# A change to a kernel

A Trainium2 kernel in raw Bass. Each change is traced through the code before it is run; then its result is given, and at the end why.

## The inputs

From the reference program:

~~~python
D_MODEL = 2048
BATCH = 1
SEQ = 256
DEPTH = 1
D_MIX = D_MODEL
SSM_WIDTH = D_MIX // 2
SSM_GROUP = 16
SSM_GROUPS = SSM_WIDTH // SSM_GROUP
SSM_STATE = 64
NSA_WIDTH = D_MIX - SSM_WIDTH
HEAD_DIM = 64
NSA_HEADS = NSA_WIDTH // HEAD_DIM
KV_HEADS = 4
Q_PER_KV = NSA_HEADS // KV_HEADS
KV_WIDTH = KV_HEADS * HEAD_DIM
CMP_BLOCK = 32
CMP_STRIDE = 16
CMP_HIDDEN = 256
SLC_BLOCK = 64
SLC_TOPK = 16
WINDOW = 512
Q_BLOCK = 128
SLC_Q_BLOCK = 64
REL_BUCKETS = 32
REL_MAX_DIST = 128
D_FF = 4 * D_MODEL
EPS = 1e-6
NEG = -1e30
FORCED_SCORE = 1e4
D_IN = SSM_WIDTH + NSA_WIDTH + 6 * KV_WIDTH + 3 * NSA_HEADS
kernel_name = "hymba_s5_nsa_hybrid_block"
~~~

The reference program's inputs, by name, type and shape:

~~~text
x: float32 [1, 256, 2048]
norm1_w: float32 [1, 2048]
w_in: float32 [1, 2048, 3632]
ssm_a_re: float32 [1, 64, 64]
ssm_a_im: float32 [1, 64, 64]
ssm_log_dt: float32 [1, 64]
ssm_b_re: float32 [1, 64, 64, 16]
ssm_b_im: float32 [1, 64, 64, 16]
ssm_c_re: float32 [1, 64, 16, 64]
ssm_c_im: float32 [1, 64, 16, 64]
ssm_d: float32 [1, 64, 16]
w_glu: float32 [1, 1024, 1024]
b_glu: float32 [1, 1024]
pe_ck: float32 [1, 32, 64]
w_ck1: float32 [1, 2048, 256]
w_ck2: float32 [1, 256, 64]
pe_cv: float32 [1, 32, 64]
w_cv1: float32 [1, 2048, 256]
w_cv2: float32 [1, 256, 64]
w_out: float32 [1, 2048, 2048]
norm2_w: float32 [1, 2048]
w_up: float32 [1, 2048, 8192]
w_down: float32 [1, 8192, 2048]
rel_table: float32 [32, 16]
norm_f_w: float32 [2048]
~~~

## The kernel

This version passes the check below. Parts that the changes do not touch are left out, as marked.

~~~python
import math
from contextlib import ExitStack
import numpy as np
import concourse.bass as bass
from concourse import mybir
SEQ, D = 256, 2048
TILES = SEQ // 128
KT = D // 128
HEADS, HD, KV = 16, 64, 4
D_IN = 3632
N_CMP, CMP_PAD = 15, 16
D_FF = 4 * D
FF_HALF = D_FF // 2
PAIRS, OCTETS = 32, 8
BUCKETS, MAX_DIST = 32, 128
EPS = 1e-6
NEG = -1e30
MAGIC = 12582912.0
TWO_PI_DOWN = 6.283185
INV_2PI = 1.0 / (2.0 * math.pi)
C1, C2 = 6.28125, 0.001934051513671875
C3 = 2.0 * math.pi - C1 - C2
PACK = {}
# ... lines 24 to 29 left out
PACK_W = _at
BIAS_W = 384
DIST_W = 768
def hybrid_layer(nc, x, w_in, w_glu, w_out, w_up, w_down, w_ck1, w_cv1, nf, params, bc, buckets, out):
    fp32, f32r = mybir.dt.float32, mybir.dt.float32r
    ACT, ALU, AX = mybir.ActivationFunctionType, mybir.AluOpType, mybir.AxisListType
    x_v = x.rearrange("(t p) n -> p t n", p=128)
    out_v = out.rearrange("(t p) n -> p t n", p=128)
    BIAS_PITCH = 128 * (BIAS_W + 1)
    bias_dram = nc.dram_tensor("bias_rows", [HEADS, BIAS_PITCH], fp32, kind="Internal").ap()
    IN_CHUNKS = [0, 1, 4, 2, 3, 5, 6]
    STREAM = []
    def four(kind, c):
        STREAM.extend((kind, c, g) for g in range(4))
# ... lines 44 to 61 left out
    SLOTS = 4
    def width(s):
        return KT * 48 if STREAM[s][0] == "gate" else 2048
    ctx = ExitStack()
    with ctx:
        BASE = 16512
        K = 1024
        def at(name, shape, dt, off):
            return nc.alloc_sbuf_tensor_at(name, shape, dt, offset=BASE + int(off * K))
        def sem(name):
            return ctx.enter_context(nc.semaphore(name))
# ... lines 73 to 75 left out
        AH = at("act_hi", [128, KT, 256], f32r, 48)
        AL = at("act_lo", [128, KT, 256], f32r, 64)
        X = at("x_rows", [128, TILES, D], fp32, 80)
# ... lines 79 to 85 left out
        BL = at("b_T", [128, OCTETS, 2, 128], fp32, 96)
        CL = at("c_blocks", [128, 2, PAIRS, 32], fp32, 104)
        CS = [at(f"cos_sin{i}", [128, 2, 2, 256], fp32, 112 + 4 * i) for i in range(2)]
# ... lines 89 to 91 left out
        uT = at("u_T", [128, OCTETS, 256], fp32, 124)
# ... lines 93 to 103 left out
        def small(name, shape):
            nonlocal o
            n = 4 * int(np.prod(shape[1:]))
            n = (n + 31) // 32 * 32
            t = at(name, shape, fp32, o)
            o += n / K
            return t
# ... lines 111 to 120 left out
        BD = at("b_blocks", [128, 2, PAIRS, 32], fp32, 172)
        bias = at("bias_neg", [128, HEADS, 256], fp32, 164)
        biasc = at("bias_cmp_neg", [128, TILES, HEADS, CMP_PAD], fp32, 180)
        M = at("rot_prod", [128, 2, 2, 256], fp32, 182)
        W = at("rot_in", [128, 2, 256], fp32, 186)
        Z = [at(f"scan{i}", [128, 2, 256], fp32, 188 + 2 * i) for i in range(2)]
        N = [at(f"back_prod{i}", [128, 2, 2, 256], fp32, 192 + 4 * i) for i in range(2)]
        S = [at(f"state{i}", [128, 2, 256], fp32, 200 + 2 * i) for i in range(2)]
        T = [at(f"o_scaled{i}", [128, 2, TILES, HD], fp32, 204 + i) for i in range(2)]
        ZH = at("z_hi", [128, OCTETS, 256], f32r, 182)
        ZL = at("z_lo", [128, OCTETS, 256], f32r, 190)
# ... lines 132 to 140 left out
        MH = at("mlp_hi", [128, 32, 256], f32r, 96)
        ML = at("mlp_lo", [128, 32, 256], f32r, 128)
        RT = [at(f"relu{i}", [128, 4, 256], fp32, 164 + 4 * i) for i in range(2)]
        SQ = [at(f"squared{i}", [128, 4, 256], fp32, 172 + 4 * i) for i in range(2)]
        NF = at("norm_f", [128, D], fp32, 182)
        junk_mlp = at("junk_mlp", [128, 512], fp32, 164)
        def P(name):
            return par[:, PACK[name][0]:PACK[name][1]]
        ident = P("ident")
        tv = P("tv")
        G = [ctx.enter_context(nc.psum_tensor(f"gemm{i}", [128, 2, 512], fp32)) for i in range(2)]
        BU = [ctx.enter_context(nc.psum_tensor(f"bu{i}", [128, 2, 256], fp32)) for i in range(2)]
        OB = ctx.enter_context(nc.psum_tensor("o_bank", [128, 512], fp32))
        YB = ctx.enter_context(nc.psum_tensor("y_bank", [128, 512], fp32))
        hid_ps = OB[0:64, :]
        TB = [BU[0][:, :, :].rearrange("p a b -> p (a b)"), BU[1][:, :, :].rearrange("p a b -> p (a b)"),
# ... lines 157 to 159 left out
        CMP_O = [G[0][:, 0, :], G[0][:, 1, :], OB[:, :], G[0][:, 0, :]]
# ... lines 161 to 164 left out
        hi_ready, lo_ready, piece_used = sem("hi_ready"), sem("lo_ready"), sem("piece_used")
# ... lines 166 to 178 left out
        bu_done, ssm_prod, ssm_rot, ssm_scan, ssm_back, ssm_state, y_done, y_out = (sem(n) for n in (
            "bu_done", "ssm_prod", "ssm_rot", "ssm_scan", "ssm_back", "ssm_state", "y_done", "y_out"))
# ... lines 181 to 183 left out
        cmp_logits, cmp_step, cmp_exp, cmp_T, cmp_T_out, cmp_o, cmp_o_out = (sem(n) for n in (
            "cmp_logits", "cmp_step", "cmp_exp", "cmp_T", "cmp_T_out", "cmp_o", "cmp_o_out"))
        qk_done, lg_ready, exp_ready, pT_done, pT_out, pv_done = (sem(n) for n in (
            "qk_done", "lg_ready", "exp_ready", "pT_done", "pT_out", "pv_done"))
        al_step, o_scaled, y_added = sem("al_step"), sem("o_scaled_done"), sem("y_added")
        yt_done, yt_hi, yt_lo = sem("yt_done"), sem("yt_hi"), sem("yt_lo")
        z_ready, z_hi, z_lo = sem("z_ready"), sem("z_hi_done"), sem("z_lo_done")
        sg_ready, mix_ready, mix_hi, mix_lo = (sem(n) for n in ("sg_ready", "mix_ready", "mix_hi", "mix_lo"))
        x_added = sem("x_added")
# ... lines 193 to 195 left out
        STEPS = []
        def pair_slot(k):
            if k % 2 == 0 and k // 2 + 1 < PAIRS // 2:
                STEPS.append(("tab", k // 2 + 1))
            if k % 2 == 1 and k // 2 + 1 < PAIRS // 2:
                STEPS.append(("trig", k // 2 + 1))
            if k + 1 < PAIRS:
                STEPS.append(("bu", k + 1))
            if k < PAIRS:
                STEPS.append(("rot", k))
                STEPS.append(("back", k))
            if 1 <= k <= PAIRS:
                STEPS.append(("state", k - 1))
            if k >= 2 and k - 2 < PAIRS:
                STEPS.append(("y", k - 2))
        slots = iter(range(PAIRS + 2))
        PROD = [("in", c) for c in range(5)] + [("gate", 0), ("in", 5), ("in", 6)]
        prod_no = {p: i for i, p in enumerate(PROD)}
        AFTER = {("in", 0, 0): [("coef_trig", 0)], ("in", 0, 1): [("coef", 0)], ("in", 0, 2): [("c_blocks", 0)],
                 ("in", 0, 3): [("b_blocks", 0), ("tab", 0), ("b_T", 0)],
                 }
        SLOT_END = {("in", 4, 0): [("hidden", 0), ("hid_T", 0)],
                    ("in", 4, 1): [("hid_T_out", 0), ("cmp_kv", 0)], ("in", 4, 2): [("cmp_kv_out", 0)],
                    ("gate", 0, 0): [("cmp_l", 0)], ("in", 5, 0): [("cmp_l_out", 0), ("cmp_l", 1)],
                    ("in", 5, 1): [("cmp_l_out", 1), ("cmp_min", 0)],
                    ("in", 5, 2): [("cmp_exp", 0), ("cmp_p", 0)],
                    ("in", 6, 0): [("cmp_T", 0)],
                    ("in", 6, 1): [("cmp_T_out", 0), ("cmp_o", 0), ("cmp_o", 1), ("cmp_o", 2)],
                    ("in", 6, 2): [("cmp_o_out", 0), ("cmp_o_out", 1), ("cmp_o_out", 2), ("cmp_o", 3)],
                    ("in", 6, 3): [("cmp_o_out", 3)]}
        pending = None
        for s, (kind, c, g) in enumerate(STREAM):
            if kind == "glu":
                break
            STEPS.append(("piece", s))
            if kind != "cmp" and pending is not None:
                STEPS.append(("evac", pending))
                if pending == 0:
                    STEPS.append(("trig", 0))
                    STEPS.append(("bu", 0))
                if pending == 2:
# ... lines 237 to 244 left out
                    pair_slot(k)
            STEPS.extend(SLOT_END.get((kind, c, g), []))
        STEPS.append(("evac", pending))
        for k in slots:
            pair_slot(k)
        G0, O0 = first_piece[("glu", 0)], first_piece[("out", 0)]
        STEPS.append(("qk", 0))
        STEPS.append(("z", 0))
        for h in range(1, HEADS + 2):
            if h < HEADS:
                STEPS.append(("qk", h))
            if h == HEADS:
                STEPS.append(("piece", O0))
            if h <= HEADS:
                STEPS.append(("pT", h - 1))
            if h == HEADS + 1:
                STEPS.append(("piece", O0 + 1))
            if h >= 2:
                STEPS.append(("pv", h - 2))
            if h >= 5 and h % 2 == 1:
                STEPS.append(("yT", (h - 5) // 2))
            if 2 <= h < 6:
                STEPS.append(("piece", G0 + h - 2))
            if h in (4, 6):
                STEPS.append(("glu_gate", (h - 4) // 2))
            if h in (5, 7):
                STEPS.append(("glu_mix", (h - 5) // 2))
        STEPS.append(("piece", O0 + 2))
        STEPS.append(("yT", 7))
        STEPS.append(("piece", O0 + 3))
        for s in range(O0 + 4, O0 + 16):
            STEPS.append(("piece", s))
            if (s - O0) % 4 == 0:
                STEPS.append(("add", (s - O0) // 4 - 1))
        STEPS.append(("add", 3))
        EVAC = {0: (u_ready, 2), 1: (u_ready, 4), 2: (kc_ready, 4), 3: (q_ready, 2), 4: (q_ready, 4),
                5: (gate_ready, 1), 6: (kv_ready, 5), 7: (kv_ready, 10)}
        block = ctx.enter_context(nc.Block())
        def compress_layout(copy, b, half):
            v = b[64 * half:64 * half + 64, :, :].rearrange("p a (m t q) -> p (a m) t q", m=2, q=2)
            for par_ in range(2):
                copy(kcat[64 * par_:64 * par_ + 64, 0:1024].rearrange("p (k h t) -> p k h t", h=2, t=128)[:, :, half, :],
                     v[:, :, :, par_], kc_ready)
        def key_layout(copy, b, a, half):
            for to in range(2):
                copy(kdup[a][64 * to:64 * to + 64, half::2, :],
                     b[64 * half:64 * half + 64, 0, :].rearrange("p (m t) -> p m t", m=2), kv_ready)
        @block.sync
        def _(sp):
# ... lines 294 to 297 left out
            def source(kind, c, g):
                if kind == "in":
                    n = IN_CHUNKS[c]
                    return w_in[g * 512:(g + 1) * 512, n * 512:(n + 1) * 512].rearrange("(k p) n -> p k n", p=128)
                if kind == "gate":
                    return w_in[:, 3584:D_IN].rearrange("(k p) n -> p k n", p=128)
                if kind == "cmp":
                    w = (w_ck1, w_cv1)[c]
                    return w[g * 1024:(g + 1) * 1024, :].rearrange("(k p) n -> p k n", p=128)
                w = w_glu if kind == "glu" else w_out
                return w[g * 512:(g + 1) * 512, c * 512:(c + 1) * 512].rearrange("(k p) n -> p k n", p=128)
            def load_piece(s):
                kind, c, g = STREAM[s]
                src = source(kind, c, g)
                if s >= SLOTS:
                    sp.wait_ge(piece_used, s - SLOTS + 1)
                n = src.shape[1] * src.shape[2]
                dst = raw[s % SLOTS][:, 0:n].rearrange("p (k n) -> p k n", n=src.shape[2])
                sp.dma_start(dst, src).then_inc(piece_in[s % SLOTS], 16)
# ... lines 317 to 356 left out
        def _(pool):
            pool.memset(CL[:, :, :, :], 0.0).then_inc(zeroed, 1)
            pool.memset(BD[:, :, :, :], 0.0).then_inc(zeroed, 1)
            pool.memset(hidk[:, :, :, :], 0.0).then_inc(zeroed, 1)
            pool.memset(kcat[:, 1024:1032], 0.0).then_inc(pads, 1)
            pool.memset(hidv[:, :, :, :, :], 0.0).then_inc(hidv_zero, 1)
            pool.wait_ge(bc_in, 16)
            pool.wait_ge(coef_step, COEF_N)
            for i, (cc, bb) in enumerate(((10, 0), (11, 1), (10, 1), (11, 0))):
                pool.tensor_tensor(bprod[:, i, :, :], bcr[:, bb, :, :],
                                   coef[:, cc, :].unsqueeze(2).to_broadcast([128, PAIRS, 16]),
                                   ALU.mult).then_inc(b_prod, 1)
            def table_turns(h):
                n = 5 * h
                if h >= 1:
                    pool.wait_ge(tab_trig, 3 * h)
                for j in range(2):
                    f = st[:, 1, 2 * h + j:2 * h + j + 1]
                    pool.tensor_scalar(turn[:, j, :], tv, f, 0.0, ALU.mult, ALU.add).then_inc(tab_work, 1)
                pool.wait_ge(tab_work, n + 2)
                pool.tensor_scalar(whole[:, :, :], turn[:, :, :], 1.0, MAGIC, ALU.mult, ALU.add).then_inc(tab_work, 1)
                pool.wait_ge(tab_work, n + 3)
                pool.tensor_scalar(whole[:, :, :], whole[:, :, :], -MAGIC, 1.0, ALU.add, ALU.mult).then_inc(tab_work, 1)
                pool.wait_ge(tab_work, n + 4)
                pool.tensor_tensor(turn[:, :, :], turn[:, :, :], whole[:, :, :], ALU.subtract).then_inc(tab_work, 1)
            def back_products(k):
                pool.wait_ge(ssm_scan, 2 * k + 2)
                if k == 0:
                    pool.wait_ge(bias_out, 16)
                    pool.wait_ge(bias_mm, 2)
                if k >= 2:
                    pool.wait_ge(ssm_state, 2 * (k - 1))
                cs = CS[(k // 2) % 2]
                for i in range(2):
                    pool.tensor_tensor(N[k % 2][:, i, :, :], Z[k % 2][:, :, :],
                                       cs[:, i, k % 2, :].unsqueeze(1).to_broadcast([128, 2, 256]),
                                       ALU.mult).then_inc(ssm_back, 1)
            for step, i in STEPS:
                if step == "tab":
                    table_turns(i)
                elif step == "back":
                    back_products(i)
                elif step == "c_blocks":
                    pool.wait_ge(h_tr, KT // 2)
                    pool.memset(vblk[:, :, :], 0.0).then_inc(cmp_zeroed, 1)
                    pool.memset(pcmp[:, :, :], 0.0).then_inc(cmp_zeroed, 1)
                elif step == "pv":
                    h = i
                    for a in range(2):
                        pool.wait_ge(o_scaled, h + 1)
                        if a:
                            pool.wait_ge(y_added, 2 * h + 1)
                        y = ynsa[:, :, h * HD:(h + 1) * HD]
                        if h == 0 and a == 0:
                            pool.wait_ge(cmp_o_out, 4)
                        pool.tensor_tensor(y, y, T[h % 2][:, a, :, :], ALU.add).then_inc(y_added, 1)
        @block.scalar
        def _(act):
# ... lines 415 to 419 left out
            def square_sum(junk_, v, part):
                nc.scalar.activation(junk_, v, ACT.Square, accum_out=part).then_inc(ss_ready, 1)
            def load_root(n):
                nc.scalar.activation(spare[:, n:n + 1], eps_ap, ACT.Sqrt).then_inc(root_loaded, 1)
            def root(n):
                act.wait_ge(sum_ready, n + 1)
                nc.scalar.activation(rs[:, 1, :], rs[:, 0, :], ACT.Sqrt, scale=1.0 / D,
                                     bias=eps_ap).then_inc(std_ready, 1)
            def h_transposed(n, gain):
                for kp in range(KT // 2):
                    act.wait_ge(h_tr, 8 * n + kp + 1)
                    for j in range(2):
                        k = 2 * kp + j
                        nc.scalar.activation(AH[:, k, :], TB[kp % 4][:, j * 256:(j + 1) * 256], ACT.Copy,
                                             scale=gain[:, k:k + 1]).then_inc(h_hi, 1)
            def split_hi(s, no, slot_value):
                slot = s % SLOTS
                act.wait_ge(piece_in[slot], slot_value)
                if no >= 2:
                    act.wait_ge(piece_used, used_before(no - 2))
                n = width(s)
                nc.scalar.activation(whi[no % 2][:, 0:n], raw[slot][:, 0:n], ACT.Copy).then_inc(hi_ready, 1)
            split_piece = [s for s in range(N0) if is_split[s]]
            def used_before(no):
                return split_piece[no] + 1
# ... lines 445 to 449 left out
            act.wait_ge(bias_mm, 1)
            nc.scalar.activation(brow[:, :], G[0][0:HEADS, 0, 0:BIAS_W], ACT.Copy, scale=-1.0).then_inc(bias_row_ready, 1)
            act.wait_ge(bias_row_ready, 1)
            act.dma_start(bass.AP(bias_dram.tensor, 0, [[BIAS_PITCH, HEADS], [BIAS_W + 1, 128], [1, BIAS_W]]),
                          brow[:, :].unsqueeze(1).to_broadcast([HEADS, 128, BIAS_W])).then_inc(bias_out, 16)
            for j in range(2):
                act.wait_ge(x_in[2 * j], 16)
# ... lines 457 to 464 left out
            def evac(g):
                b = G[g % 2]
                kind, c = PROD[g]
                s_last = first_piece[(kind, c)] + (0 if kind == "gate" else 3)
                act.wait_ge(piece_used, s_last + 1)
                if kind == "gate":
                    nc.scalar.activation(gates[:, :, :], b[:, :, 0:48], ACT.Sigmoid).then_inc(gate_ready, 1)
# ... lines 472 to 487 left out
            def act_copy(dst, src, signal):
                nc.scalar.activation(dst, src, ACT.Copy).then_inc(signal, 1)
            def table_trig(h):
                act.wait_ge(tab_work, 5 * h + 5)
                if h >= 2:
                    act.wait_ge(ssm_back, 4 * (h - 1))
                cs = CS[h % 2]
                nc.scalar.activation(cs[:, 1, :, :], turn[:, :, :], ACT.Sin, scale=TWO_PI_DOWN).then_inc(tab_trig, 1)
                nc.scalar.activation(whole[:, :, :], turn[:, :, :], ACT.Abs).then_inc(tab_trig, 1)
                act.wait_ge(tab_trig, 3 * h + 2)
                nc.scalar.activation(cs[:, 0, :, :], whole[:, :, :], ACT.Sin, scale=-TWO_PI_DOWN,
                                     bias=half_pi_ap).then_inc(tab_trig, 1)
            for step, i in STEPS:
                if step == "piece":
                    if is_split[i]:
                        split_hi(i, split_no[i], 16 * (i // SLOTS + 1))
                elif step == "evac":
                    evac(i)
                elif step == "trig":
                    table_trig(i)
# ... lines 508 to 520 left out
                elif step == "hidden":
                    act.wait_ge(piece_used, first_piece[("cmp", 1)] + 2)
                    nc.scalar.activation(hrow[:, :], hid_ps, ACT.Gelu_apprx_tanh).then_inc(hrow_ready, 1)
                elif step == "hid_T_out":
                    act.wait_ge(hid_T, 1)
# ... lines 526 to 545 left out
                        nc.scalar.activation(pcT[:, 4 * t:4 * t + 4, :], G[0][:, t, :].rearrange("p (k q) -> p k q", q=128),
                                             ACT.Copy).then_inc(cmp_T_out, 1)
                elif step == "cmp_o_out":
                    act.wait_ge(cmp_o, i + 1)
                    nc.scalar.activation(ynsa[:, i // 2, 512 * (i % 2):512 * (i % 2) + 512], CMP_O[i],
                                         ACT.Copy).then_inc(cmp_o_out, 1)
                elif step == "z":
                    act.wait_ge(y_out, OCTETS)
                    for j in range(4):
                        v = uT[:, 2 * j:2 * j + 2, :]
                        nc.scalar.activation(v, v, ACT.Gelu_apprx_tanh).then_inc(z_ready, 1)
                    for j in range(4):
                        act.wait_ge(z_ready, j + 1)
                        nc.scalar.activation(ZH[:, 2 * j:2 * j + 2, :], uT[:, 2 * j:2 * j + 2, :], ACT.Copy).then_inc(z_hi, 1)
                elif step == "glu_gate":
                    c = i
                    act.wait_ge(piece_used, G0 + 2 * c + 2)
                    for m in range(4):
                        n = 4 * c + m
                        nc.scalar.activation(mixv[c][:, m, :], G[1][:, m // 2, (m % 2) * 256:(m % 2 + 1) * 256],
                                             ACT.Sigmoid, bias=P("bglu")[:, n:n + 1]).then_inc(sg_ready, 1)
                elif step == "glu_mix":
                    c = i
# ... lines 569 to 573 left out
                elif step == "add":
                    for t in range(TILES):
                        act.wait_ge(x_added, 2 * i + t + 1)
                        act.wait_ge(ss_ready, 2 + 2 * i + t)
                        square_sum(junk[0][:, 0:512], X[:, t, 512 * i:512 * i + 512], parts[:, t, i:i + 1])
                elif step == "qk":
                    h = i
                    for a in range(2):
                        for t in (1, 0):
                            j = 4 * h + 2 * a + (1 - t)
                            act.wait_ge(lg_ready, j + 1)
                            if h >= 2 and a == 0 and t == 1:
                                act.wait_ge(pT_done, 2 * (h - 1))
# ... lines 587 to 600 left out
            def mlp_split(i, base, j, per):
                s = base + j
                no = SP0 + (base - N0) + j
                slot = s % SLOTS
                act.wait_ge(piece_in[slot], i * (4 * per) + 16 * (s // SLOTS + 1))
                act.wait_ge(piece_used, i * per + (s - 1))
                nc.scalar.activation(whi[no % 2][:, :], raw[slot][:, :], ACT.Copy).then_inc(hi_ready, 1)
            def last_sums(c):
                for t in range(TILES):
                    act.wait_ge(x_added, 16 + 2 * c + t + 1)
                    act.wait_ge(ss_ready, 10 + 2 * c + t)
                    square_sum(junk_mlp[:, :], X[:, t, 512 * c:512 * c + 512], parts[:, t, c:c + 1])
            def relu(i, f, c, per):
                act.wait_ge(piece_used, i * (4 * per) + (N0 + 64 * f + 4 * c + 4))
                if f or c > 0:
                    act.wait_ge(sq_ready, i * per + max(8 * f + c - 1, 1))
                nc.scalar.activation(RT[c % 2][:, :, :].rearrange("p m t -> p (m t)"),
                                     G[c % 2][:, :, :].rearrange("p a n -> p (a n)"),
                                     ACT.Relu).then_inc(relu_ready, 1)
            def squared_hi(i, f, c, per, dst):
                act.wait_ge(sq_ready, i * per + (8 * f + c + 1))
                if f and isinstance(i, int) and c == 0:
                    act.wait_ge(piece_used, N0 + 64)
                nc.scalar.activation(dst, SQ[c % 2][:, :, :], ACT.Copy).then_inc(mlp_hi, 1)
# ... lines 625 to 668 left out
        def _(dve):
            V = nc.vector
# ... lines 671 to 673 left out
            def link(ins):
                n[0] += 1
                ins.then_inc(coef_step, 1)
                dve.wait_ge(coef_step, n[0])
# ... lines 678 to 692 left out
            def row_scales(k, n_parts):
                V.tensor_reduce(out=rs[:, 0, :], in_=parts[:, :, 0:n_parts], axis=AX.X, op=ALU.add).then_inc(sum_ready, 1)
                dve.wait_ge(std_ready, k + 1)
                V.reciprocal(rs[:, 1, :], rs[:, 1, :]).then_inc(rinv_ready, 1)
                dve.wait_ge(rinv_ready, k + 1)
                if k < 2:
                    for t in range(TILES):
                        V.tensor_scalar(diag[:, t, :], ident, rs[:, 1, t:t + 1], None, ALU.mult).then_inc(diag_ready, 1)
            def h_transposed(k, gain):
                for kt in range(KT):
                    kp = kt // 2
                    dve.wait_ge(h_hi, 16 * k + 2 * kp + 2)
                    V.scalar_tensor_tensor(out=AL[:, kt, :], in0=TB[kp % 4][:, (kt % 2) * 256:(kt % 2 + 1) * 256],
                                           scalar=gain[:, kt:kt + 1], in1=AH[:, kt, :].bitcast(fp32), op0=ALU.mult,
                                           op1=ALU.subtract).then_inc(h_lo, 1)
# ... lines 708 to 734 left out
            def c_in_blocks():
                dve.wait_ge(zeroed, 4)
                dve.wait_ge(bc_in, 16)
                for half in range(2):
                    p = slice(64 * half, 64 * half + 64)
                    w = slice(16 * half, 16 * half + 16)
                    V.tensor_copy(CL[p, 0, :, w], bcr[p, 2, :, :]).then_inc(c_blocks, 1)
                    V.tensor_scalar(CL[p, 1, :, w], bcr[p, 3, :, :], -1.0, None, ALU.mult).then_inc(c_blocks, 1)
            def b_in_blocks():
                dve.wait_ge(b_prod, 4)
                for half in range(2):
                    p = slice(64 * half, 64 * half + 64)
                    w = slice(16 * half, 16 * half + 16)
                    V.tensor_tensor(BD[p, 0, :, w], bprod[p, 0, :, :], bprod[p, 1, :, :], ALU.subtract).then_inc(b_blocks, 1)
                    V.tensor_tensor(BD[p, 1, :, w], bprod[p, 2, :, :], bprod[p, 3, :, :], ALU.add).then_inc(b_blocks, 1)
            def split_lo(s, no):
                dve.wait_ge(hi_ready, no + 1)
                n = width(s)
                V.tensor_tensor(wlo[s % SLOTS][:, 0:n], raw[s % SLOTS][:, 0:n], whi[no % 2][:, 0:n].bitcast(fp32),
                                ALU.subtract).then_inc(lo_ready, 1)
            def rotate_and_scan(k):
                cs = CS[(k // 2) % 2]
# ... lines 757 to 766 left out
                if k >= 1:
                    dve.wait_ge(ssm_scan, 2 * k)
                V.tensor_tensor(W[:, 0, :], M[:, 0, 0, :], M[:, 1, 1, :], ALU.add).then_inc(ssm_rot, 1)
                V.tensor_tensor(W[:, 1, :], M[:, 0, 1, :], M[:, 1, 0, :], ALU.subtract).then_inc(ssm_rot, 1)
                if k >= 2:
                    dve.wait_ge(ssm_back, 2 * (k - 1))
                for i in range(2):
                    dve.wait_ge(ssm_rot, 2 * k + i + 1)
                    V.tensor_tensor_scan(Z[k % 2][:, i, :], r, W[:, i, :], 0.0, ALU.mult, ALU.add).then_inc(ssm_scan, 1)
            def turned_states(k):
                dve.wait_ge(ssm_back, 2 * k + 2)
                if k >= 2:
                    dve.wait_ge(y_done, k - 1)
                b = N[k % 2]
                V.tensor_tensor(S[k % 2][:, 0, :], b[:, 0, 0, :], b[:, 1, 1, :], ALU.subtract).then_inc(ssm_state, 1)
                V.tensor_tensor(S[k % 2][:, 1, :], b[:, 0, 1, :], b[:, 1, 0, :], ALU.add).then_inc(ssm_state, 1)
            def octet_out(q):
                dve.wait_ge(y_done, 4 * q + 4)
                V.scalar_tensor_tensor(out=uT[:, q, :], in0=uT[:, q, :], scalar=P("d")[:, q:q + 1],
                                       in1=YB[:, (q % 2) * 256:(q % 2 + 1) * 256], op0=ALU.mult,
                                       op1=ALU.add).then_inc(y_out, 1)
            def dve_copy(dst, src, signal):
                V.tensor_copy(dst, src).then_inc(signal, 1)
            CM = [0]
            def cmp_link(ins):
                CM[0] += 1
                ins.then_inc(cmp_step, 1)
                dve.wait_ge(cmp_step, CM[0])
            TH = TILES * HEADS
            for step, i in STEPS:
                if step == "piece":
                    if is_split[i]:
                        split_lo(i, split_no[i])
                elif step == "evac":
                    kind, cc = PROD[i]
                    if kind == "in" and cc in (2, 5, 6):
                        dve.wait_ge(piece_used, first_piece[(kind, cc)] + 4)
                        if cc == 2:
                            compress_layout(dve_copy, G[i % 2], 1)
# ... lines 806 to 813 left out
                elif step == "flat":
                    dve.wait_ge(kc_ready, 4)
                    dve.wait_ge(pads, 1)
                    for kind in range(2):
                        v = kcat[:, 512 * kind:512 * kind + 16]
                        win = bass.AP(v.tensor, v.offset, [list(v.ap[0]), [1, KT], [8, 64]])
                        V.tensor_tensor(flat[:, kind, :, :], win, P("pek" if kind == 0 else "pev").unsqueeze(2)
                                        .to_broadcast([128, KT, 64]), ALU.add).then_inc(flat_ready, 1)
                elif step == "rot":
                    rotate_and_scan(i)
# ... lines 824 to 855 left out
                elif step == "qk":
# ... lines 857 to 862 left out
                    for a in range(2):
                        for t in (1, 0):
                            cols = slice(0, 256) if t else slice(256, 384)
                            b = bias[:, h, :] if t else bias[:, h, 128:256]
                            V.tensor_tensor_reduce(out=lg[h % 2][:, a, cols], in0=G[0][:, a, cols], in1=b, scale=1.0,
                                                   scalar=3.0e38, op0=ALU.add, op1=ALU.min,
                                                   accum_out=nmax[h % 2][:, 2 * a + t:2 * a + t + 1]
                                                   ).then_inc(lg_ready, 1)
                elif step == "pT":
                    h = i
# ... lines 873 to 879 left out
                    V.tensor_copy(pT[h % 2][:, 1, :], TB[1][:, 0:384]).then_inc(pT_out, 1)
                    dve.wait_ge(al_step, 2 * h + 1)
                    gv = gates[:, :, 3 * h + 1:3 * h + 3].rearrange("p t a -> p a t")
                    V.tensor_tensor(alpha[h % 2][:, 1, :].rearrange("p (a t) -> p a t", a=2),
                                    alpha[h % 2][:, 0, :].rearrange("p (a t) -> p a t", a=2), gv,
                                    ALU.mult).then_inc(al_step, 1)
                elif step == "z":
                    for j in range(4):
                        dve.wait_ge(z_hi, j + 1)
                        V.tensor_tensor(ZL[:, 2 * j:2 * j + 2, :], uT[:, 2 * j:2 * j + 2, :],
                                        ZH[:, 2 * j:2 * j + 2, :].bitcast(fp32), ALU.subtract).then_inc(z_lo, 1)
                elif step == "glu_gate":
                    dve.wait_ge(sg_ready, 4 * i + 4)
                    V.tensor_tensor(mixv[i][:, :, :], mixv[i][:, :, :], uT[:, 4 * i:4 * i + 4, :],
                                    ALU.mult).then_inc(mix_ready, 1)
                elif step == "glu_mix":
                    dve.wait_ge(mix_hi, i + 1)
                    V.tensor_tensor(AL[:, 4 * i:4 * i + 4, :], mixv[i][:, :, :],
                                    AH[:, 4 * i:4 * i + 4, :].bitcast(fp32), ALU.subtract).then_inc(mix_lo, 1)
                elif step == "yT":
                    dve.wait_ge(yt_hi, i + 1)
                    V.tensor_tensor(AL[:, 8 + i, :], YB[:, 0:256], AH[:, 8 + i, :].bitcast(fp32),
                                    ALU.subtract).then_inc(yt_lo, 1)
                elif step == "add":
                    dve.wait_ge(piece_used, O0 + 4 * i + 4)
                    if i == 0:
                        for q in range(4):
                            dve.wait_ge(x_in[q], 32)
                    for t in range(TILES):
                        v = X[:, t, 512 * i:512 * i + 512]
                        V.tensor_tensor(v, v, G[i % 2][:, t, :], ALU.add).then_inc(x_added, 1)
                elif step == "pv":
                    h = i
                    dve.wait_ge(pv_done, h + 1)
                    dve.wait_ge(al_step, 2 * h + 2)
                    if h >= 2:
                        dve.wait_ge(y_added, 2 * (h - 1))
# ... lines 917 to 923 left out
            def mlp_split(i, base, j, per):
                no = SP0 + (base - N0) + j
                dve.wait_ge(hi_ready, i * per + (no + 1))
                slot = (base + j) % SLOTS
                V.tensor_tensor(wlo[slot][:, :], raw[slot][:, :], whi[no % 2][:, :].bitcast(fp32),
                                ALU.subtract).then_inc(lo_ready, 1)
            def square(i, f, cc, per):
                dve.wait_ge(relu_ready, i * per + (8 * f + cc + 1))
                if f or cc > 0:
                    dve.wait_ge(mlp_lo, i * per + max(8 * f + cc - 1, 1))
                V.tensor_tensor(SQ[cc % 2][:, :, :], RT[cc % 2][:, :, :], RT[cc % 2][:, :, :],
                                ALU.mult).then_inc(sq_ready, 1)
            def squared_lo(i, f, cc, per, dst, hi):
                dve.wait_ge(mlp_hi, i * per + (8 * f + cc + 1))
                V.tensor_tensor(dst, SQ[cc % 2][:, :, :], hi.bitcast(fp32), ALU.subtract).then_inc(mlp_lo, 1)
            def down_rows(i, f, cc, per, cols):
                dve.wait_ge(piece_used, i * (8 * per) + (N0 + 64 * f + 32 + 8 * cc + 8))
                bank = G[cc % 2]
                for t in range(TILES):
                    v = X[:, t, cols]
                    V.tensor_tensor(v, v, bank[:, t, :], ALU.add).then_inc(x_added, 1)
            def gain_rows(cc):
                dve.wait_ge(nf_in, 16)
                for t in range(TILES):
                    dve.wait_ge(ss_ready, 10 + 2 * cc + t + 1)
                    v = X[:, t, 512 * cc:512 * cc + 512]
                    V.tensor_tensor(v, v, NF[:, 512 * cc:512 * cc + 512], ALU.mult).then_inc(gained, 1)
# ... lines 951 to 994 left out
        def _(pe):
            T_ = nc.tensor
            def mm(o_, l, r, start, stop):
                return T_.matmul(o_, l, r, start=start, stop=stop, skip_group_check=True)
            def three(o_, wh, wl, ah, al, start, stop, stationary):
                if stationary:
                    mm(o_, wh, ah, start, False)
                    mm(o_, wh, al, False, False)
                    return mm(o_, wl, ah, False, stop)
                mm(o_, ah, wh, start, False)
                mm(o_, ah, wl, False, False)
                return mm(o_, al, wh, False, stop)
            def norm_transposes(n):
                for kp in range(KT // 2):
                    if kp == 0:
                        pe.wait_ge(diag_ready, 2 * n + 2)
                    if kp >= 4:
                        pe.wait_ge(h_lo, 16 * n + 2 * (kp - 3))
                    for j in range(2):
                        for t in range(TILES):
                            k = 2 * kp + j
                            last = mm(TB[kp % 4][:, j * 256 + t * 128:j * 256 + (t + 1) * 128],
                                      X[:, t, k * 128:(k + 1) * 128], diag[:, t, :], True, True)
                    last.then_inc(h_tr, 1)
            pe.wait_ge(oh_in, 16)
            pe.wait_ge(par_in, 16)
            table = oh[:, DIST_W + BIAS_W:]
            mm(G[0][0:HEADS, 0, 0:BIAS_W], table, oh[:, DIST_W:DIST_W + BIAS_W], True, True).then_inc(bias_mm, 1)
            for t in range(TILES):
                for n in range(CMP_PAD):
# ... lines 1025 to 1030 left out
            def weights_tiles(s, no, k0, b, tiles, start, stop):
                wh, wl = whi[no % 2], wlo[s % SLOTS]
                for k in range(4):
                    for m in tiles:
                        w = slice(512 * k + 128 * m, 512 * k + 128 * m + 128)
                        last = three(b[:, m // 2, (m % 2) * 256:(m % 2 + 1) * 256], wh[:, w], wl[:, w],
                                     AH[:, k0 + k, :], AL[:, k0 + k, :],
                                     start and k == 0 and m % 2 == 0, stop and k == 3, True)
                return last
            def row_tiles(s, no, ah, al, b, width, start, stop):
                wh, wl = whi[no % 2], wlo[s % SLOTS]
                for k in range(4):
                    for t in range(TILES):
                        w = slice(512 * k, 512 * k + 512) if width == 512 else slice(512 * k + 256, 512 * k + 512)
                        o_ = b[:, t, :] if width == 512 else b[:, 1, t * 256:(t + 1) * 256]
                        first = start and k == 0 and (width == 512 or t == 0)
                        last = three(o_, wh[:, w], wl[:, w], ah(k)[:, t * 128:(t + 1) * 128],
                                     al(k)[:, t * 128:(t + 1) * 128], first, stop and k == 3, False)
                return last
            for step, i in STEPS:
                if step == "piece":
                    s = i
                    kind, c, g = STREAM[s]
                    if kind == "cmp":
                        pe.wait_ge(piece_in[s % SLOTS], 16 * (s // SLOTS + 1))
                        pe.wait_ge(flat_ready, c + 1)
                        for k in range(8):
                            kt = 8 * g + k
                            last = mm(hid_ps[:, 256 * c:256 * c + 256], flat[:, c, kt, :],
                                      raw[s % SLOTS][:, 256 * k:256 * k + 256], kt == 0, kt == 15)
                        last.then_inc(piece_used, 1)
                        continue
                    if kind == "glu":
                        no = split_no[s]
                        if s == G0:
                            pe.wait_ge(z_lo, 4)
                        if s == G0 + 2:
                            pe.wait_ge(sg_ready, 4)
                        pe.wait_ge(lo_ready, no + 1)
                        wh, wl = whi[no % 2], wlo[s % SLOTS]
                        for k in range(4):
                            for m in range(4):
                                w = slice(512 * k + 128 * m, 512 * k + 128 * m + 128)
                                last = three(G[1][:, m // 2, (m % 2) * 256:(m % 2 + 1) * 256], wh[:, w], wl[:, w],
                                             ZH[:, 4 * g + k, :], ZL[:, 4 * g + k, :],
                                             g == 0 and k == 0 and m % 2 == 0, g == 1 and k == 3, True)
                        last.then_inc(piece_used, 1)
                        continue
                    if kind == "out":
                        if c == 0 and g == 0:
                            pe.wait_ge(lg_ready, 4 * HEADS)
                            pe.wait_ge(mix_lo, 2)
                        if c == 1 and g == 0:
                            pe.wait_ge(sg_ready, 8)
                        if c >= 2 and g == 0:
                            pe.wait_ge(x_added, 2 * (c - 1))
                        if c == 0 and g >= 2:
                            pe.wait_ge(yt_lo, 4 * (g - 1))
                        pe.wait_ge(lo_ready, split_no[s] + 1)
                        row_tiles(s, split_no[s], lambda k: AH[:, 4 * g + k, :], lambda k: AL[:, 4 * g + k, :],
                                  G[c % 2], 512, g == 0, g == 3).then_inc(piece_used, 1)
                        continue
                    g_no = prod_no[(kind, c)]
                    b = G[g_no % 2]
                    if g == 0 and g_no >= 2:
                        pe.wait_ge(*EVAC[g_no - 2])
                    if kind == "gate":
                        pe.wait_ge(lo_ready, split_no[s] + 1)
                        wh, wl = whi[split_no[s] % 2], wlo[s % SLOTS]
                        for t in range(TILES):
                            for k in range(KT):
                                w = slice(48 * k, 48 * k + 48)
                                q = slice(t * 128, (t + 1) * 128)
                                last = three(b[:, t, 0:48], wh[:, w], wl[:, w], AH[:, k, q], AL[:, k, q],
                                             k == 0, k == KT - 1, False)
                        last.then_inc(piece_used, 1)
                        continue
                    pe.wait_ge(lo_ready, split_no[s] + 1)
# ... lines 1109 to 1115 left out
                    else:
                        last = weights_tiles(s, no, 4 * g, b, range(4), g == 0, g == 3)
                    last.then_inc(piece_used, 1)
                elif step == "b_T":
                    pe.wait_ge(b_blocks, 4)
# ... lines 1121 to 1248 left out
                def up_chunk(i, c, per):
                    for g in range(4):
                        j = 4 * c + g
                        pe.wait_ge(lo_ready, i * (4 * per) + (sp0 + j + 1))
                        if f == 0 and c == 0 and per == 0:
                            pe.wait_ge(h_lo, 16 + 4 * g + 4)
                        weights_tiles(up0 + j, sp0 + j, 4 * g, G[c % 2], range(4), g == 0, g == 3).then_inc(piece_used, 1)
# ... lines 1256 to 1263 left out
                def down_chunk(i, c, per, last_up):
                    for g in range(8):
                        j = 32 + 8 * c + g
                        pe.wait_ge(lo_ready, i * (8 * per) + (sp0 + j + 1))
                        if last_up and g == 7:
                            pe.wait_ge(mlp_lo, 8 * f + 8)
                        row_tiles(up0 + j, sp0 + j, lambda k: MH[:, 4 * g + k, :], lambda k: ML[:, 4 * g + k, :],
                                  G[c % 2], 512, g == 0, g == 7).then_inc(piece_used, 1)
# ... lines 1272 to 1279 left out
COEF_N = 25
def _buckets():
    dist = np.arange(0, SEQ)
    exact = BUCKETS // 2
    large = exact + (np.log(np.maximum(dist, 1).astype(np.float32) / exact)
                     / np.float32(math.log(MAX_DIST / exact)) * (BUCKETS - exact)).astype(np.int32)
    b = np.where(dist < exact, dist, np.minimum(large, BUCKETS - 1))
    hot = np.zeros((BUCKETS + 1, DIST_W + BIAS_W), np.float32)
    for m in range(DIST_W):
        hot[b[m - 512] if m >= 512 else BUCKETS, m] = 1.0
    for j in range(BIAS_W):
        hot[b[255 - j] if j <= 255 else BUCKETS, DIST_W + j] = 1.0
    return hot
def kernel(**inputs):
# ... lines 1294 to 1296 left out
    def pairs(v):
        v = v.reshape(PAIRS, 2, 64, *v.shape[2:])
        return np.moveaxis(v, 0, 2).reshape(128, PAIRS, *v.shape[3:])
    def columns(v):
        return v.reshape(-1, 128).T
# ... lines 1302 to 1327 left out
    for name, v in arrays.items():
        feed["in_" + name] = np.ascontiguousarray(v)
        args.append(nc.dram_tensor("in_" + name, v.shape, mybir.dt.float32, kind="ExternalInput").ap())
    out = nc.dram_tensor("out_0", (SEQ, D), mybir.dt.float32, kind="ExternalOutput").ap()
# ... lines 1332 to 1335 left out
~~~

## The check

Each version is built for the chip and then run in the instruction-level simulator with its race detector on. The run must end, and the outputs must be finite and agree with the reference within bounds. A version can fail by a data race, a semaphore race, a deadlock, NaN or inf, wrong values, a read of memory that it has not written, or a refusal by the build. The simulator fills memory that was never written with NaN and refuses most reads of bytes that still belong to an earlier tile.

## Change 1, to the kernel above

~~~diff
--- before.py
+++ after.py
@@ -222,12 +222,12 @@
                     ("in", 6, 0): [("cmp_T", 0)],
                     ("in", 6, 1): [("cmp_T_out", 0), ("cmp_o", 0), ("cmp_o", 1), ("cmp_o", 2)],
                     ("in", 6, 2): [("cmp_o_out", 0), ("cmp_o_out", 1), ("cmp_o_out", 2), ("cmp_o", 3)],
-                    ("in", 6, 3): [("cmp_o_out", 3)]}
+                    ("in", 6, 3): [("cmp_o_out", 3), ("gelu", 0), ("gelu", 1), ("gelu", 2)]}
         pending = None
         for s, (kind, c, g) in enumerate(STREAM):
             if kind == "glu":
                 break
-            STEPS.append(("piece", s))
+            STEPS.extend([("split", s), ("product", s)])
             if kind != "cmp" and pending is not None:
                 STEPS.append(("evac", pending))
                 if pending == 0:
@@ -248,32 +248,39 @@
         for k in slots:
             pair_slot(k)
         G0, O0 = first_piece[("glu", 0)], first_piece[("out", 0)]
+        def split(s):
+            STEPS.append(("split", s))
+        AT_HEAD = {h: G0 + h - 2 for h in range(2, 6)}
+        AT_HEAD.update({12: O0, 14: O0 + 1})
+        STEPS.append(("gelu", 3))
         STEPS.append(("qk", 0))
         STEPS.append(("z", 0))
         for h in range(1, HEADS + 2):
+            if h + 1 in AT_HEAD:
+                split(AT_HEAD[h + 1])
             if h < HEADS:
                 STEPS.append(("qk", h))
-            if h == HEADS:
-                STEPS.append(("piece", O0))
             if h <= HEADS:
                 STEPS.append(("pT", h - 1))
-            if h == HEADS + 1:
-                STEPS.append(("piece", O0 + 1))
             if h >= 2:
                 STEPS.append(("pv", h - 2))
             if h >= 5 and h % 2 == 1:
                 STEPS.append(("yT", (h - 5) // 2))
-            if 2 <= h < 6:
-                STEPS.append(("piece", G0 + h - 2))
+            if h in AT_HEAD:
+                STEPS.append(("product", AT_HEAD[h]))
             if h in (4, 6):
                 STEPS.append(("glu_gate", (h - 4) // 2))
             if h in (5, 7):
                 STEPS.append(("glu_mix", (h - 5) // 2))
-        STEPS.append(("piece", O0 + 2))
+            if h == HEADS:
+                split(O0 + 2)
+        STEPS.append(("product", O0 + 2))
+        split(O0 + 3)
         STEPS.append(("yT", 7))
-        STEPS.append(("piece", O0 + 3))
+        STEPS.append(("product", O0 + 3))
         for s in range(O0 + 4, O0 + 16):
-            STEPS.append(("piece", s))
+            split(s)
+            STEPS.append(("product", s))
             if (s - O0) % 4 == 0:
                 STEPS.append(("add", (s - O0) // 4 - 1))
         STEPS.append(("add", 3))
@@ -400,6 +407,11 @@
                     pool.wait_ge(h_tr, KT // 2)
                     pool.memset(vblk[:, :, :], 0.0).then_inc(cmp_zeroed, 1)
                     pool.memset(pcmp[:, :, :], 0.0).then_inc(cmp_zeroed, 1)
+                elif step == "z":
+                    for j in range(4):
+                        pool.wait_ge(z_hi, j + 1)
+                        pool.tensor_tensor(ZL[:, 2 * j:2 * j + 2, :], uT[:, 2 * j:2 * j + 2, :],
+                                           ZH[:, 2 * j:2 * j + 2, :].bitcast(fp32), ALU.subtract).then_inc(z_lo, 1)
                 elif step == "pv":
                     h = i
                     for a in range(2):
@@ -498,7 +510,7 @@
                 nc.scalar.activation(cs[:, 0, :, :], whole[:, :, :], ACT.Sin, scale=-TWO_PI_DOWN,
                                      bias=half_pi_ap).then_inc(tab_trig, 1)
             for step, i in STEPS:
-                if step == "piece":
+                if step == "split":
                     if is_split[i]:
                         split_hi(i, split_no[i], 16 * (i // SLOTS + 1))
                 elif step == "evac":
@@ -549,13 +561,13 @@
                     act.wait_ge(cmp_o, i + 1)
                     nc.scalar.activation(ynsa[:, i // 2, 512 * (i % 2):512 * (i % 2) + 512], CMP_O[i],
                                          ACT.Copy).then_inc(cmp_o_out, 1)
+                elif step == "gelu":
+                    act.wait_ge(y_out, 2 * i + 2)
+                    v = uT[:, 2 * i:2 * i + 2, :]
+                    nc.scalar.activation(v, v, ACT.Gelu_apprx_tanh).then_inc(z_ready, 1)
                 elif step == "z":
-                    act.wait_ge(y_out, OCTETS)
                     for j in range(4):
-                        v = uT[:, 2 * j:2 * j + 2, :]
-                        nc.scalar.activation(v, v, ACT.Gelu_apprx_tanh).then_inc(z_ready, 1)
-                    for j in range(4):
-                        act.wait_ge(z_ready, j + 1)
+                        act.wait_ge(z_ready, 4)
                         nc.scalar.activation(ZH[:, 2 * j:2 * j + 2, :], uT[:, 2 * j:2 * j + 2, :], ACT.Copy).then_inc(z_hi, 1)
                 elif step == "glu_gate":
                     c = i
@@ -794,7 +806,7 @@
                 dve.wait_ge(cmp_step, CM[0])
             TH = TILES * HEADS
             for step, i in STEPS:
-                if step == "piece":
+                if step == "split":
                     if is_split[i]:
                         split_lo(i, split_no[i])
                 elif step == "evac":
@@ -883,11 +895,6 @@
                     V.tensor_tensor(alpha[h % 2][:, 1, :].rearrange("p (a t) -> p a t", a=2),
                                     alpha[h % 2][:, 0, :].rearrange("p (a t) -> p a t", a=2), gv,
                                     ALU.mult).then_inc(al_step, 1)
-                elif step == "z":
-                    for j in range(4):
-                        dve.wait_ge(z_hi, j + 1)
-                        V.tensor_tensor(ZL[:, 2 * j:2 * j + 2, :], uT[:, 2 * j:2 * j + 2, :],
-                                        ZH[:, 2 * j:2 * j + 2, :].bitcast(fp32), ALU.subtract).then_inc(z_lo, 1)
                 elif step == "glu_gate":
                     dve.wait_ge(sg_ready, 4 * i + 4)
                     V.tensor_tensor(mixv[i][:, :, :], mixv[i][:, :, :], uT[:, 4 * i:4 * i + 4, :],
@@ -1048,7 +1055,7 @@
                                      al(k)[:, t * 128:(t + 1) * 128], first, stop and k == 3, False)
                 return last
             for step, i in STEPS:
-                if step == "piece":
+                if step == "product":
                     s = i
                     kind, c, g = STREAM[s]
                     if kind == "cmp":
~~~

### Trace

1. Hunks in order.
 - SLOT_END: `("gelu", 0..2)` are appended after `("cmp_o_out", 3)` at `("in", 6, 3)`.
 - STEPS, input part: each `("piece", s)` becomes `("split", s)` then `("product", s)`.
 - STEPS, head part: `("gelu", 3)` goes before `("qk", 0)`. `AT_HEAD` = {2: G0, 3: G0+1, 4: G0+2, 5: G0+3, 12: O0, 14: O0+1}. The split comes one head earlier, the product comes at that head. O0+2 and later are reordered around `yT 7`.
 - Pool: new step "z" writes ZL from uT and ZH, waits `z_hi`, increments `z_lo`.
 - Scalar: "piece" becomes "split"; new "gelu" waits `y_out`, writes uT, increments `z_ready`; "z" now waits `z_ready` 4 each time.
 - Vector: "piece" becomes "split"; its "z" block is removed.
 - Tensor: "piece" becomes "product"; the body and its waits are unaltered.

2. Early gelu: can uT still be in use? Gelu i waits `y_out` ≥ 2i+2, and `octet_out` raises `y_out` once per octet after `y_done` 4q+4, in queue order. Octets 2i and 2i+1 therefore have their reads and writes by the Vector engine behind them, and their y products follow the pair's earlier matmuls. Gelu 3 waits for 8, which equals the old `y_out, OCTETS`.

3. Can gelu 2 block Scalar before work that octet 5 needs? Octet 5 ends with pair 23. Its table is h = 11, whose "trig" sits in `pair_slot(21)`, and y 23 sits in `pair_slot(25)`. The number of pair slots placed before `("in", 6, 3)` depends on lines 237 to 244, which are left out. If there is one slot per piece from `("in", 1, 0)`, the count passes 25, but that is not shown. This stays an open, secondary point.

4. New Pool z: operands. All three are SBUF tensors, so the PSUM ban does not touch them. The f32r output is the dtype that the Vector version wrote; the Trainium skill does not say whether Pool has a further rule for it.
 Memory: ZH is at 182 to 190 and ZL at 190 to 198, over M, W, Z and N (192 to 200). Scalar's ZH writes follow `z_ready` 4, hence gelu 3, hence `y_out` 8, by which time all 32 pairs are finished. Pool waits `z_hi` j+1, so its write is behind that chain, and its reads of uT and ZH are behind it too. Consecutive Pool instructions write different rows and read no Pool output, so the warning of the Trainium skill (GPSIMD Engine Reference) that Pool cores are not ordered with each other does not apply.

5. What did the removed Vector z order? It carried `z_hi` waits. The later Vector reads of uT in "glu_gate" follow `sg_ready` 4, whose activations follow `piece_used` G0+2. The tensor engine reached that only after `z_lo` 4. So those reads are behind Pool z and the gelus. Increments of `z_lo` are all on Pool now, 4 in all, and the reader waits for 4. This closes.

6. Split ahead of product: whi and wlo. `split_hi` for number no waits `used_before(no - 2)`, so whi[no % 2] is free. For glu: split G0+2 at h = 3 needs product G0, issued at h = 2 before it. Split G0+1 at h = 2 needs the piece two splits back, an input piece. wlo[s % 4] is guarded through `piece_in`, whose load waited `piece_used` s-3. Products stay in stream order G0, G0+1, G0+2, G0+3, O0, O0+1, so `piece_used` still counts pieces.

7. Glu products at h = 2..5 sit where the old pieces sat. The tensor engine at h = 2 waits `z_lo` 4 and `lo_ready`; Vector's split of G0 comes at h = 1, Pool z right after qk 0. At h = 4 product G0+2 waits `sg_ready` 4, which "glu_gate" 0 raises in STEPS after the product at that head. Does that bind? The gate step at h = 4 is Scalar's and follows `piece_used` G0+2, that is product G0+1 at h = 3. Scalar reaches it after its h = 4 split of G0+3, whose `used_before` needs only G0+1. Nothing in it needs product G0+2, so this does not close a cycle.

8. The out products. O0 used to be placed at `if h == HEADS:` (h = 16); O0+1 at h = 17. Now `AT_HEAD.update({12: O0, 14: O0 + 1})` puts them at h = 12 and 14. The tensor body for "out" with c = 0, g = 0 keeps:
 `pe.wait_ge(lg_ready, 4 * HEADS)`, that is 64, and `pe.wait_ge(mix_lo, 2)`.
 mix_lo: "glu_mix" runs at h = 5 and 7, so 2 is available by h = 12. Is `lg_ready` 64 available?

9. Count `lg_ready`. The Vector "qk" step for head h loops a in 2 and t in 2, each with `.then_inc(lg_ready, 1)`: 4 per head. Scalar's `j = 4 * h + 2 * a + (1 - t)` with `lg_ready` ≥ j+1 confirms this numbering. Head 0 gives 1 to 4, head 7 gives 29 to 32, head 15 gives 61 to 64. In the order before the change, at h = 16, qk 15 had been placed at h = 15, so 64 could be reached.

10. Now run h = 12. STEPS gets `("qk", 12)`, `("pT", 11)`, `("pv", 10)`, then `("product", O0)`. The tensor engine walks STEPS in order, so before the wait it has issued qk 0 to 12 only. At most 13 × 4 = 52 increments can follow. qk 13, 14 and 15 lie at h = 13, 14 and 15, behind the wait in the same tensor stream.

11. Could Vector raise the missing 12 without those matmuls? Its "qk" reads `G[0][:, a, cols]`, the logits of that head written by the tensor engine, and `qk_done` is the semaphore named for it. The exact waiting lines 857 to 862 are left out. If they did not wait for the matmul, the version would be racing for every head, which contradicts a passing base. So Vector stalls at head 13 and `lg_ready` stays at 52.

12. Could the wait be harmless because a sequencer passes it? A wait blocks the instructions behind it on its own engine; PE's reorder window only pulls weight loads ahead, as the Trainium skill (TensorE: Matmul & The Clock Gate) states. The qk matmuls stay behind. The cycle is therefore: tensor waits for Vector's `lg_ready` 64, Vector waits for qk 13 behind the tensor wait. The wait itself exists for a reason: out chunk 0 goes to `G[c % 2]` = G[0], the logits' bank pair.

13. Remaining places. O0+1 at h = 14 would be later in the same stream. O0+2 and O0+3 wait `yt_lo` 4 and 8: yT 0 to 6 are at h = 5 to 17, and yT 7 precedes product O0+3. These are consistent among themselves. From O0+4 on, split and product follow each other as before.

14. Weighing. The stall at h = 12 is fixed by counts, 52 against 64, on every schedule. The gelu position has an unseen slot count, and a fault there would also be a stall. No unordered access was found earlier. The forecast is a deadlock at the first out product.

Verdict before the run: it deadlocks (chance of passing: 3 in 100).

### Result

The version deadlocked.

~~~text
DeadlockException: Deadlock detected!
simulate(): machine quiescent with 6 timeline(s) still parked — deadlock:
  Core 0: PE waits for DVE, DVE waits for PE.
  The program has branches, so an instruction said to be still to come may never run.
  Core 0: PE is stuck at I-5962 (EventSemaphore, just before kernel.py:1005): lg_ready (Sem171) is 52 and must be >= 64. DVE I-9902 (ISA, kernel.py:879) would add 1, but comes 2 instructions after I-3014, where DVE is stuck; 11 more instructions would add to it.
  Core 0: DVE is stuck at I-3014 (EventSemaphore, just before kernel.py:879): qk_done (Sem170) is 13 and must be >= 14. PE I-5991 (Matmult, kernel.py:1005) would add 1, but comes 28 instructions after I-5962, where PE is stuck; 2 more instructions would add to it.
  Core 0: SP is stuck at I-226 (DMACopy, kernel.py:329): yt_done (Sem179) is 4 and must be >= 8. PE I-6012 (Matmult, kernel.py:1212) would add 1, but comes 45 instructions after I-5962, where PE is stuck; 3 more instructions would add to it.
  Core 0: PL is stuck at I-849 (TensorTensor, kernel.py:424): o_scaled_done (Sem177) is 11 and must be >= 12. DVE I-3030 (TensorTensor, kernel.py:924) would add 1, but comes 15 instructions after I-3014, where DVE is stuck; 4 more instructions would add to it.
  Core 0: ACT is stuck at I-1377 (EventSemaphore, just before kernel.py:601): lg_ready (Sem171) is 52 and must be >= 53. DVE I-9902 (ISA, kernel.py:879) would add 1, but comes 2 instructions after I-3014, where DVE is stuck; 11 more instructions would add to it.
~~~

## Trying a fix

Steps 8 to 11 found it: `lg_ready` 52 against 64 is PE at product O0, head 12; `qk_done` 13 against 14 is DVE at head 13. With its wait for `lg_ready` 64 kept, O0 must follow qk 15; `AT_HEAD` 16 and 17 restore the heads of both products, while their splits stay one head earlier.

~~~diff
--- before.py
+++ after.py
@@ -252,5 +252,5 @@
             STEPS.append(("split", s))
         AT_HEAD = {h: G0 + h - 2 for h in range(2, 6)}
-        AT_HEAD.update({12: O0, 14: O0 + 1})
+        AT_HEAD.update({HEADS: O0, HEADS + 1: O0 + 1})
         STEPS.append(("gelu", 3))
         STEPS.append(("qk", 0))
~~~

PE now issues qk 15 before it waits for 64, so DVE can supply every count. Splits O0 and O0+1 land at heads 15 and 16. Split O0+2, at the end of head 16, needs only product O0, placed just before it. The failed run already got through the early gelus and Pool z. The remaining risk lies in the tail after head 12, notably split O0+3 ahead of yT 7 and unseen SP waits. Chance of passing: 90 in 100.

The patched version passed the check.

The pass confirms that both out products can wait until heads 16 and 17; the patched version was not run on a chip. It cures the fault but gives up their move to heads 12 and 14. Their splits move from heads 11 and 13 to 15 and 16, still one head before the products. By the counts, heads 15 and 16 would also do, untested. "needs only product O0" is false: `split_hi` for O0+2 also waits for `piece_in[slot]`.

## Why change 1 failed

A wait in an in-order stream can count only on increments that do not need work behind it in that stream. The rule is the code's own counts, confirmed by the message; by those counts a chip would hang too (not run). Before the change, `if h == HEADS:` placed the first out product after the last head's logits, and so protected the unaltered wait in its body.

The trace in hindsight. The forecast was right. Steps 9 to 11 decided it.

Step 4 is false in "write different rows": `ZL[:, 2 * j:2 * j + 2, :]` covers the same 128 partitions each time and differs in octets, so the writes are still disjoint.

Step 11 inferred the `qk_done` wait from left-out lines; the message confirms it. Step 3 left the early gelu open, resting on unprinted slot counts. The tensor engine reached O0, beyond `z_lo` 4, so gelu 2 did not stall this run; the patched version keeps that placement and passed.

To carry over. When a product is moved earlier in a shared step list, recount every wait in its unaltered body against the increments that steps before the new place can give, and check which PSUM bank that wait was protecting.
